# A change to a kernel

A Trainium2 kernel in Tile. Each change is traced through the code before it is run; then its result is given, and at the end why.

## The inputs

From the reference program:

~~~python
D_MODEL = 1024
BATCH = 1
SEQ = 256
DEPTH = 2
DEC_BATCH = 8
DEC_SEQ = 4
PAST_LEN = 1024
PAGE_SIZE = 128
N_BRANCH = 4
BRANCH_W = D_MODEL // 4
NORM_EPS = 1e-6
A_BLOCKS = 4
A_BLOCK_W = BRANCH_W // A_BLOCKS
A_CONV_W = 4
A_C = 8.0
B_HEAD = 64
B_HEADS = BRANCH_W // B_HEAD
B_DECAY_LORA = 64
B_AAA_LORA = 64
B_GATE_LORA = 128
B_GN_EPS = 64e-5
B_SPLITS = (BRANCH_W, BRANCH_W, BRANCH_W, B_DECAY_LORA, B_AAA_LORA, B_GATE_LORA)
B_COLS = BRANCH_W * 3 + B_DECAY_LORA + B_AAA_LORA + B_GATE_LORA
C_HEADS = 4
C_EXPAND = 128
C_VDIM = BRANCH_W // C_HEADS
C_FDIM = C_HEADS * C_EXPAND
C_CHUNK = 64
D_HEADS = 4
D_HEAD = BRANCH_W // D_HEADS
D_PATTERNS = ((128, 1), (512, 4), (2048, 16))
D_WIN_MAX = 2048
D_QBLOCK = 128
ROPE_THETA = 10000.0
NEG_INF = -1e30
D_FF = 3 * D_MODEL
FFN_CONV_W = 3
N_IN = 2 * BRANCH_W + B_COLS + 2 * C_FDIM + 5 * BRANCH_W + N_BRANCH * D_MODEL
kernel_name = 'hybrid_rglru_rwkv7_hgrn2_dilated_step'
~~~

The reference program's inputs, by name, type and shape:

~~~text
x_prompt: float32 [1, 256, 1024]
x_sample: float32 [8, 4, 1024]
state_a_h: float32 [2, 8, 256]
state_a_conv: float32 [2, 8, 3, 256]
state_b_wkv: float32 [2, 8, 4, 64, 64]
state_b_shift: float32 [2, 8, 1024]
state_c_s: float32 [2, 8, 4, 128, 64]
cache_d_k: float32 [2, 8, 1024, 4, 64]
cache_d_v: float32 [2, 8, 1024, 4, 64]
state_ffn_conv: float32 [2, 8, 2, 3072]
norm1_g: float32 [2, 1024]
w_in: float32 [2, 1024, 7936]
a_conv_w: float32 [2, 4, 256]
a_conv_b: float32 [2, 256]
a_gx_w: float32 [2, 4, 64, 64]
a_gx_b: float32 [2, 256]
a_ga_w: float32 [2, 4, 64, 64]
a_ga_b: float32 [2, 256]
a_lambda: float32 [2, 256]
b_mu: float32 [2, 1024]
b_w0: float32 [2, 256]
b_w2: float32 [2, 64, 256]
b_a0: float32 [2, 256]
b_a2: float32 [2, 64, 256]
b_g2: float32 [2, 128, 256]
b_k_k: float32 [2, 256]
b_k_a: float32 [2, 256]
b_r_k: float32 [2, 4, 64]
b_ln_w: float32 [2, 256]
b_ln_b: float32 [2, 256]
c_lb: float32 [2, 512]
c_norm_g: float32 [2, 64]
w_branch: float32 [2, 4, 256, 1024]
w_out: float32 [2, 1024, 1024]
norm2_g: float32 [2, 1024]
ffn_w_gate: float32 [2, 1024, 3072]
ffn_w_up: float32 [2, 1024, 3072]
ffn_conv_w: float32 [2, 3, 3072]
ffn_conv_b: float32 [2, 3072]
ffn_w_down: float32 [2, 3072, 1024]
final_norm_g: float32 [1024]
~~~

## The kernel

This version passes the check below. Parts that the changes do not touch are left out, as marked.

~~~python
from contextlib import ExitStack
import numpy as np
import concourse.bass as bass
import concourse.tile as tile
from concourse import mybir
from concourse._compat import with_exitstack
F32 = mybir.dt.float32
F32R = mybir.dt.float32r
U8 = mybir.dt.uint8
AF = mybir.ActivationFunctionType
ALU = mybir.AluOpType
AX = mybir.AxisListType
PSUM = bass.MemoryType.PSUM
ADD, SUB, MUL, MAX = ALU.add, ALU.subtract, ALU.mult, ALU.max
P = 128
DM = 1024
KT = DM // P
TP = 256
NB = 8
TS = 4
NS = NB * TS
N = TP + NS
L = 2
NF = 24
EPS = 1e-6
GN_EPS = 64e-5
WDEC = float(np.exp(-0.5)) * 0.5
TINY = 2.0 ** -60
NEG = -1e30
PARAMS = [
# ... lines 31 to 34 left out
POFF, NPV = {}, 0
# ... lines 36 to 38 left out
CONSTS = [
# ... lines 40 to 43 left out
COFF, NCST = {}, 0
# ... lines 45 to 47 left out
MASKS = [("u1", 64), ("u2", 64), ("u4", 64), ("u8", 64), ("u16", 64), ("u32", 64),
         ("b1", 32), ("l2", 32), ("l4", 32), ("l8", 32), ("l16", 32), ("s1d", 32), ("us", 128), ("ui", 128),
         ("sus", 32), ("sui", 32), ("s1", 32), ("s2", 32), ("sdg", 32)]
MOFF, NMSK = {}, 0
# ... lines 52 to 54 left out
def _constants():
    c = np.zeros((P, NCST), np.float32)
    more = {}
    def put(name, v):
        c[:, COFF[name]:COFF[name] + v.shape[1]] = v
# ... lines 60 to 62 left out
    put("id4", np.tile(np.eye(32), (4, 1)))
# ... lines 64 to 67 left out
    put("rst", np.tile(r, (P, 1)))
    def bias(d):
        n = (d <= 128).astype(int) + ((d % 4 == 0) & (d <= 512)) + ((d % 16 == 0) & (d <= 2048))
        n = np.where(d >= 0, n, 0)
        return np.where(n > 0, np.log(np.maximum(n, 1)), NEG)
# ... lines 73 to 82 left out
    more["rope"] = np.tile(np.stack([np.cos(ang), np.sin(ang)], axis=1), (4, 1, 1))
    put("vexp", (np.arange(NB)[None] == ((i % NS) // TS)[:, None]).astype(np.float32))
    m = np.zeros((P, NMSK), np.float32)
    def putm(name, v):
        m[:, MOFF[name]:MOFF[name] + v.shape[1]] = v
    s, t = i[:, None] % 64, np.arange(64)[None]
    for w in (1, 2, 4, 8, 16, 32):
        def half(a, b):
            return (a // (2 * w) == b // (2 * w)) & (a % (2 * w) < w) & (b % (2 * w) >= w)
# ... lines 92 to 100 left out
    same = s // TS == t // TS
# ... lines 102 to 108 left out
def dkeys():
    p = np.arange(512)
    return np.concatenate([p[p % 16 < 4], np.arange(512, 1024)])
TAGS = {"w": (4096, 3), "h": (4096, 3), "l": (4096, 3), "th": (1152, 8), "tp": (1152, 24), "y": (1152, 5), "yb": (1152, 4),
        "tmp": (1152, 4), "rs": (1152, 1), "a": (1280, 10), "b": (1152, 20), "kb": (2048, 10), "c2": (2688, 10), "kc": (2048, 7),
        "sm": (512, 8)}
BANKS = {"pm": 3, "xb": 2, "xc": 3}
GAP = {"B": 2, "S": 0, "C": 1, "D": 1, "E": 3}
STEPS = 4
PROJ = {"A": (2, 3, 0, 1),
# ... lines 119 to 121 left out
ORDER = "pA pB pC g0 g2 pD g1 g3"
@with_exitstack
def trunk(ctx, tc, I, O):
    nc = tc.nc
    V, G, S = nc.vector, nc.gpsimd, nc.scalar
    cp = ctx.enter_context(tc.tile_pool(name="cp", bufs=1))
    sb = ctx.enter_context(tc.tile_pool(name="sb", bufs=1))
    ps = ctx.enter_context(tc.tile_pool(name="ps", bufs=1, space=PSUM))
    uid = [0]
    def nm(s):
        uid[0] += 1
        return f"{s}{uid[0]}"
    def R(shape, tag, dt=F32):
        size, bufs = TAGS[tag]
        assert int(np.prod(shape[1:])) * 4 <= size, (shape, tag)
        return sb.tile(shape, dt, name=nm(tag), tag=tag, bufs=bufs)
    def T(tag, w=N, dt=F32):
        return R([P, w], tag, dt)
    def X(tag):
        return ps.tile([P, 512], F32, name=nm(tag), tag=tag, bufs=BANKS[tag])
    def fl(t):
        return t.rearrange("p a b -> p (a b)")
    def mm(o, a, b, start=True, stop=True):
        return nc.tensor.matmul(o, a, b, start=start, stop=stop)
    def tr(o, i):
        nc.tensor.transpose(o, i, ident)
    def act(o, i, f, **kw):
        S.activation(o, i, f, **kw)
    def lnexp():
        load = tc.keep_in_program_order(S.preload_act_table_set("natural_log_exp_and_others"))
        return tc.issue_after(load.ins)
    def tt(e, o, a, b, op):
        e.tensor_tensor(o, a, b, op)
    def stt(o, a, s, b, op0, op1):
        V.scalar_tensor_tensor(o, a, s, b, op0, op1)
    def ts(o, a, s1, op0, s2=None, op1=None, e=None):
        if op1 is None:
            (e or V).tensor_scalar(o, a, s1, None, op0)
        else:
            (e or V).tensor_scalar(o, a, s1, s2, op0, op1)
    def bc(ap, axis, shape):
        return ap.unsqueeze(axis).to_broadcast(shape)
    x = cp.tile([P, KT, N], F32, name="x")
    pv = cp.tile([P, L, NPV], F32, name="pv")
    cst = cp.tile([P, NCST], F32, name="cst")
    msk = cp.tile([P, NMSK], U8, name="msk")
# ... lines 168 to 170 left out
    for dst, src, k in ((x, I["xT"], 0), (early, I["w1"][0, 2], 0), (x, I["xT"], 2), (x, I["xT"], 4),
                        (early, I["w1"][0, 2], 4), (x, I["xT"], 6)):
        k = slice(k, k + (2 if dst is x else 4))
        nc.sync.dma_start(dst[:, k], src[:, k])
    ones = cp.tile([P, P], F32, name="ones")
    V.memset(ones, 1.0)
    rones = cp.tile([P, P], F32R, name="rones")
    V.tensor_copy(rones, ones)
    few = cp.tile([P, 4], F32, name="few")
# ... lines 180 to 182 left out
    def load_constants():
        nc.gpsimd.dma_start(cst, I["cst"])
        t = R([P, 2, P], "c2")
        nc.gpsimd.dma_start(t, I["blk"])
        act(blk, t, AF.Copy)
        for a in range(0, NMSK, 640):
            b = min(a + 640, NMSK)
            t = T("c2", b - a)
            nc.gpsimd.dma_start(t, I["msk"][:, a:b])
            G.tensor_copy(msk[:, a:b], t)
    def C(name, a=0, b=None):
        w = dict(CONSTS)[name]
        return cst[:, COFF[name] + a:COFF[name] + (w if b is None else b)]
    def M(name):
        return msk[:, MOFF[name]:MOFF[name] + dict(MASKS)[name]]
    def Mn(name, n):
        return bc(M(name), 1, [P, n, dict(MASKS)[name]])
    ident = C("ident")
    blk = cp.tile([P, 2, P], F32R, name="blk")
    bones, cent = blk[:, 0], blk[:, 1]
    qb = cp.tile([P, 2, 8, 32], F32, name="qb")
    qn = cp.tile([P, 2, P], F32, name="qn")
    zs = cp.tile([P, 5, NS], F32, name="zs")
    for t in (qb, qn, zs):
        G.memset(t, 0.0)
    der = cp.tile([P, L, 32], F32, name="der")
    DOFF = {n: 2 * i for i, n in enumerate(["hgx", "hga", "sn", "sp", "hw0", "ha0", "ka5", "ka1"])}
    DOFF.update(lb=16, om=20, no=24)
    def pcol(l, name, j=0):
        o = POFF[name] + j
        return pv[:, l, o:o + 1]
    def dcol(l, name, j=0):
        o = DOFF[name] + j
        return der[:, l, o:o + 1]
    def pgrp(name, n):
        return pv[:, :, POFF[name]:POFF[name] + n]
    def dgrp(name, n):
        return der[:, :, DOFF[name]:DOFF[name] + n]
    def derive():
# ... lines 222 to 224 left out
        lam = cp.tile([P, 8, L, 2], F32, name="lam")
# ... lines 226 to 241 left out
        lbt = cp.tile([P, 5, 4], F32, name="lbt")
# ... lines 243 to 258 left out
    def chunk(src, raw=None):
        n = (raw if src is None else src).shape[1]
        if raw is None:
            raw = R([P, n, P], "w")
            nc.sync.dma_start(raw, src)
        hi, lo = R([P, n, P], "h", F32R), R([P, n, P], "l", F32R)
        act(hi, raw, AF.Copy)
        tt(V, lo, raw, hi, SUB)
        return hi, lo
    def prod(o, w, k0, acts, start=True, stop=True):
        hi, lo = w
        n = len(acts)
        for i, (ah, al) in enumerate(acts):
            k = k0 + i
            mm(o, hi[:, k], ah, start=start and i == 0, stop=False)
            mm(o, hi[:, k], al, start=False, stop=False)
            mm(o, lo[:, k], ah, start=False, stop=stop and i == n - 1)
    turn = [0]
    def PM(free=False):
        turn[0] += 1
        return X("xc" if free and turn[0] % 2 else "pm")[:, :N]
    def split(tags, src, scale=None, eng=None):
        h, lo = tags() if callable(tags) else (T(tags, dt=F32R), T(tags, dt=F32R))
        if scale is None:
            act(h, src, AF.Copy)
            tt(eng or V, lo, src, h, SUB)
        else:
            act(h, src, AF.Copy, scale=scale)
            stt(lo, src, scale, h, MUL, SUB)
        return h, lo
    def exact(o, m, src, tag, eng=None):
        h, lo = split(tag, src, eng=eng)
        mm(o, m, h, stop=False)
        mm(o, m, lo, start=False)
    def square_sum(last=False):
        p = X("xc")[:, :N]
        acc = None
        table = lnexp()
        for k in range(KT):
            q = T("tmp")
            if k < KT - 1:
                tt(G, q, x[:, k], x[:, k], MUL)
            else:
                act(q, x[:, k], AF.Square)
            if acc is not None and (k < KT - 1 or not last):
                tt(G, q, q, acc, ADD)
            acc = q
            if last and k >= KT - 2:
                mm(p, ones, q, start=k == KT - 2, stop=k == KT - 1)
        if not last:
            exact(p, rones, acc, "tmp")
        r = T("rs")
        with table:
            act(r, p, AF.Ln, scale=1.0 / DM, bias=eps)
            act(r, r, AF.Exp, scale=-0.5)
        return r
    def norm(gname, l):
        return scaled(gname, l), square_sum()
    def scaled(gname, l):
        return [split("tp", x[:, k], scale=pcol(l, gname, k)) for k in range(KT)]
    def side_by_side(srcs, acts, first):
        ws = [chunk(s) for s in srcs]
        outs = [PM(True) for _ in srcs]
        for k, part in ((0, acts[:first]), (first, acts[first:])):
            for o, w in zip(outs, ws):
                prod(o, w, k, part, start=k == 0, stop=k > 0)
        return outs
    def first_norm():
        pin = tc.keep_in_program_order
        tp = [[T("tp", dt=F32R) for _ in range(2)] for _ in range(KT)]
        w = [R([P, KT, P], t, F32R) for t in "hl"]
        p = X("xc")[:, :N]
        def parts(k):
            c = pcol(0, "n1", k)
            pin(S.activation(tp[k][0], x[:, k], AF.Copy, scale=c))
            pin(V.scalar_tensor_tensor(tp[k][1], x[:, k], c, tp[k][0], MUL, SUB))
        def weights(h):
            pin(S.activation(w[0][:, h], early[:, h], AF.Copy))
            pin(V.tensor_tensor(w[1][:, h], early[:, h], w[0][:, h], SUB))
        def squares(k):
            q, q2 = T("tmp"), T("tmp")
            pin(S.activation(q, x[:, k], AF.Square))
            pin(V.tensor_tensor(q2, x[:, k + 1], x[:, k + 1], MUL))
            late = pin(V.tensor_tensor(q, q, q2, ADD))
            mm(p, ones, q, start=k == 0, stop=k == KT - 2)
            return late
        squares(0)
        parts(0)
        parts(1)
        weights(slice(0, 4))
        parts(2)
        parts(3)
        squares(2)
        weights(slice(4, 8))
        parts(4)
        parts(5)
        squares(4)
        parts(6)
        parts(7)
        late = squares(6)
        r = T("rs")
        pin(S.activation(r, p, AF.Ln, scale=1.0 / DM, bias=eps))
        late2 = pin(S.activation(r, r, AF.Exp, scale=-0.5))
        return [tuple(t) for t in tp], r, w, (late.ins, late2.ins)
    def sv(ap):
        return ap[:, TP:N].rearrange("p (b t) -> p b t", t=TS)
    def need(cols, j):
        while j not in cols:
            yield "wait"
        return cols.pop(j)
    def rows(h):
        return slice(64 * (h % 2), 64 * (h % 2) + 64)
    def hr(h):
        return slice(NS * h, NS * h + NS)
    def branch_a(l, cols, rs, ys):
        st = R([P, 2, NB, 4], "sm")
        G.dma_start(st, I["sa"][l])
        gw = R([P, 4, P], "kc")
        G.dma_start(gw, I["agw"][l])
        ho = R([P, 2, 1 + NB], "sm")
        co = R([P, 2, 1 + NB, 3], "sm")
        w = 312
        ge, ex = [], []
        for i in range(2):
            p = yield from need(cols, 2 + i)
            g = T("a")
            tt(V, g, p, rs, MUL)
            act(g, g, AF.Gelu_apprx_tanh)
            ge.append(g)
        for i in range(2):
            p = yield from need(cols, i)
            e = T("a", 315)
            es = e[:, 259:315].rearrange("p (b t) -> p b t", t=7)
            tt(V, e[:, 3:259], p[:, :TP], rs[:, :TP], MUL)
            tt(V, es[:, :, 3:7], sv(p), sv(rs), MUL)
            G.memset(e[:, 0:3], 0.0)
            G.tensor_copy(es[:, :, 0:3], st[:, i, :, 1:4])
            G.tensor_copy(co[:, i, 0], e[:, 256:259])
            G.tensor_copy(co[:, i, 1:], es[:, :, 4:7])
            ex.append(e)
        y, st2 = [], []
        for i in range(2):
            e = ex[i]
            xc = T("a", w)
            ts(xc, e[:, 0:w], pcol(l, "acw", i), MUL, pcol(l, "acb", i), ADD)
            for j in range(1, 4):
                stt(xc, e[:, j:j + w], pcol(l, "acw", 2 * j + i), xc, MUL, ADD)
            pg, pa = X("xc")[:, :w], X("xc")[:, :w]
            mm(pg, gw[:, i], xc)
            mm(pa, gw[:, 2 + i], xc)
            yield
            gx, ga = T("a", w), T("a", w)
            act(gx, pg, AF.Tanh, scale=0.5, bias=dcol(l, "hgx", i))
            act(ga, pa, AF.Tanh, scale=0.5, bias=dcol(l, "hga", i))
            a, tn = e[:, 0:w], T("a", w)
            act(tn, ga, AF.Tanh, scale=dcol(l, "sp", i), bias=dcol(l, "sp", i))
            act(a, ga, AF.Exp, scale=dcol(l, "sn", i), bias=dcol(l, "sn", i))
            stt(gx, gx, 1.0, xc, ADD, MUL)
            tt(G, ga, a, a, MUL)
            stt(tn, ga, 1.0, tn, ADD, MUL)
            ts(ga, tn, TINY, MAX)
            st2.append((xc, gx, ga, a, tn))
        for xc, gx, ga, a, tn in st2:
            act(ga, ga, AF.Ln)
        for xc, gx, ga, a, tn in st2:
            act(ga, ga, AF.Exp, scale=-0.5)
        for i, (xc, gx, ga, a, tn) in enumerate(st2):
            tt(G, tn, tn, ga, MUL)
            stt(gx, gx, 0.5, tn, MUL, MUL)
            a7 = a[:, 256:312].rearrange("p (b t) -> p b t", t=7)
            b7 = gx[:, 256:312].rearrange("p (b t) -> p b t", t=7)
            G.memset(a7[:, :, 2:3], 0.0)
            G.tensor_copy(b7[:, :, 2:3], st[:, i, :, 0:1])
            h = xc
            V.tensor_tensor_scan(h, a, gx, 0.0, MUL, ADD)
            h7 = h[:, 256:312].rearrange("p (b t) -> p b t", t=7)
            G.tensor_copy(ho[:, i, 0:1], h[:, 255:256])
            G.tensor_copy(ho[:, i, 1:].unsqueeze(2), h7[:, :, 6:7])
            yy = ge[i]
            tt(G, yy[:, :TP], h[:, :TP], yy[:, :TP], MUL)
            tt(G, sv(yy), h7[:, :, 3:7], sv(yy), MUL)
        nc.sync.dma_start(O["a_h"][l], ho)
        nc.sync.dma_start(O["a_conv"][l], co)
        for _ in range(12):
            yield
        for i in range(2):
            y.append(split("y", ge[i], eng=G))
            yield
        ys[0] = y
    def branch_b(l, cols, rs, ys_, spawn):
        sh = R([P, 8, NB], "sm")
        G.dma_start(sh, I["bsh"][l])
        lora = R([P, 2, 256], "kb")
        G.dma_start(lora, I["lora"][l])
        so = R([P, 8, 1 + NB], "sm")
        cm = {}
        for j in (6, 7, 2, 0, 4, 3, 1, 5):
            p = yield from need(cols, 10 + j)
            t, d = T("b"), T("b")
            tt(V, t, p, rs, MUL)
            t4 = sv(t)
            tt(G, d[:, 1:N], t[:, 0:N - 1], t[:, 1:N], SUB)
            ts(d[:, 0:1], t[:, 0:1], -1.0, MUL, e=G)
            tt(G, sv(d)[:, :, 0], sh[:, j], t4[:, :, 0], SUB)
            G.tensor_copy(so[:, j, 0:1], t[:, TP - 1:TP])
            G.tensor_copy(so[:, j, 1:], t4[:, :, TS - 1])
            stt(t, d, pcol(l, "mu", j), t, MUL, ADD)
            cm[j] = t
            if j == 6:
                act(t[0:64], t[0:64], AF.Tanh)
            elif j == 7:
                act(t, t, AF.Tanh, scale=0.5)
                ts(t, t, 0.5, MUL, 0.5, ADD)
        nc.sync.dma_start(O["b_shift"][l], so)
        r, k, v, wa, gl = [cm[0], cm[1]], [cm[2], cm[3]], [cm[4], cm[5]], cm[6], cm[7]
        at, rt, bt, kt, bv, elast = [], [], [], [], [], []
        lm = T("sm", 8)
        fac = T("sm", 8)
        els = R([P, 2, NB], "sm")
        pre = []
        for i in range(2):
            f = slice(i * P, (i + 1) * P)
            pw, pa = X("xb")[:, :N], X("xb")[:, :N]
            first = mm(pw, lora[0:64, 0, f], wa[0:64])
            with tc.issue_after(first.ins):
                mm(pa, lora[64:128, 0, f], wa[64:128])
            kk = T("b")
            act(kk, k[i], AF.Square, scale=pcol(l, "kk", i))
            yield
            lw, ta = T("b"), T("b")
            act(lw, pw, AF.Tanh, scale=0.5, bias=dcol(l, "hw0", i))
            act(ta, pa, AF.Tanh, scale=0.5, bias=dcol(l, "ha0", i))
            ts(lw, lw, -WDEC, MUL, -WDEC, ADD)
            lc = T("b")
            V.tensor_tensor_scan(lc, C("rst"), lw, 0.0, MUL, ADD)
            tt(G, lw, lc, lw, SUB)
            pre.append([lw, ta, lc, kk])
        for i in range(2):
            pn = X("xb")[:, :N]
            exact(pn, bones, pre[i][3], "b")
            yield
            ts(pre[i][3], pn, 1e-24, MAX, float(2 ** 20), MUL)
        for q in pre:
            act(q[3], q[3], AF.Ln)
        for q in pre:
            act(q[3], q[3], AF.Exp, scale=-0.5, bias=ln2x10)
        for i in range(2):
            lw, ta, lc, kk = pre[i]
            k2 = T("b")
            stt(kk, k[i], pcol(l, "kk", i), kk, MUL, MUL)
            ts(k2, ta, dcol(l, "ka5", i), MUL, dcol(l, "ka1", i), ADD)
            tt(G, k2, k2, k[i], MUL)
            b = T("b")
            stt(b, ta, 1.0, kk, ADD, MUL)
            ep, em = T("b"), T("b")
            for c in range(3):
                s = slice(c * P, c * P + P) if c < 2 else slice(TP, N)
                kn, kp = {}, {}
                if c < 2:
                    mid = lc[:, c * P + 63:c * P + 64]
                    n_ = lm[:, 2 * i + c:2 * i + c + 1]
                    ts(n_, mid, -1.0, MUL)
                    kn, kp = {"bias": n_}, {"bias": mid}
                act(ep[:, s], lc[:, s], AF.Exp, **kn)
                act(em[:, s], lc[:, s], AF.Exp, scale=-1.0, **kp)
                act(lw[:, s], lw[:, s], AF.Exp, **kn)
            tt(G, fac[:, 4 + i:5 + i], lc[:, 191:192], lc[:, 127:128], ADD)
            act(fac[:, 2 * i:2 * i + 1], fac[:, 4 + i:5 + i], AF.Exp, bias=lm[:, 2 * i:2 * i + 1])
            act(fac[:, 2 * i + 1:2 * i + 2], lc[:, 255:256], AF.Exp, bias=lm[:, 2 * i + 1:2 * i + 2])
            G.tensor_copy(els[:, i], sv(ep)[:, :, TS - 1])
            tt(V, ep, r[i], ep, MUL)
            stt(lw, kk, -1.0, lw, MUL, MUL)
            stt(b, b, 0.5, em, MUL, MUL)
            tt(G, em, k2, em, MUL)
            at.append(lw)
            rt.append(ep)
            bt.append(b)
            kt.append(em)
            rk = r[i]
            stt(rk, rk, pcol(l, "rk", i), k2, MUL, MUL)
            pb = X("xb")[:, :N]
            exact(pb, bones, rk, "b")
            yield
            tt(V, rk, pb, v[i], MUL)
            bv.append(rk)
        py = [T("b"), T("b")]
        done = []
        def samples():
            sc = slice(TP, N)
            p = X("xb")
            for n, (a, q) in enumerate(((bt, at), (kt, at), (bt, rt), (kt, rt))):
                for h in range(4):
                    mm(p[hr(h), n * NS:(n + 1) * NS], a[h // 2][rows(h), sc], q[h // 2][rows(h), sc])
            for h in range(4):
                mm(p[hr(h), P:P + 64], v[h // 2][rows(h), sc], ident[rows(h), rows(h)])
            yield
            abT, Y, Xi, t1 = (T("sm", NS) for _ in range(4))
            act(abT, p[:, :NS], AF.Copy)
            G.memset(Y, 0.0)
            V.copy_predicated(Y, M("sdg"), ones[:, :NS])
            V.copy_predicated(Y, M("s1"), abT)
            V.transpose(Xi, Y)
            for n, mk in enumerate(("sus", "sui", "sui")):
                V.copy_predicated(zs[:, n], M(mk), p[:, (n + 1) * NS:(n + 2) * NS])
            stk = T("b", 192)
            vh = stk[:, P:192]
            act(vh, p[:, P:192], AF.Copy)
            p = X("xb")
            for h in range(4):
                i, z = h // 2, 64 * (h % 2)
                one = ident[rows(h), rows(h)]
                mm(p[z:z + NS, i * 64:i * 64 + 64], bt[i][rows(h), sc], one)
                mm(p[z + NS:z + 64, i * 64:i * 64 + 64], kt[i][rows(h), sc], one)
            act(stk[:, :P], p[:, :P], AF.Copy)
            uv = R([P, 2, 64], "sm")
            for h in range(4):
                z = 64 * (h % 2) + NS
                G.tensor_copy(uv[z:z + NS, h // 2], vh[hr(h)])
            p = X("xb")
            for h in range(4):
                mm(p[hr(h), :NS], abT[hr(h)], Xi[hr(h)])
            yield
            act(t1, p[:, :NS], AF.Copy)
            p = X("xb")
            for h in range(4):
                mm(p[hr(h), :NS], t1[hr(h)], Y[hr(h)])
            yield
            V.copy_predicated(Y, M("s2"), p[:, :NS])
            s0 = [R([P, NB, 64], "kb") for _ in range(2)]
            for i in range(2):
                nc.sync.dma_start(s0[i], I["bs0"][l, :, i])
            sar = []
            for src in (at, rt):
                p = X("xb")
                for h in range(4):
                    mm(p[hr(h)], src[h // 2][rows(h), sc], s0[h // 2][rows(h)].rearrange("p b v -> p (b v)"))
                yield
                own, t = R([P, NB, 64], "kb"), T("sm", 64)
                tt(V, own, p.rearrange("p (b v) -> p b v", b=NB), bc(C("vexp"), 2, [P, NB, 64]), MUL)
                V.tensor_reduce(t, own.rearrange("p b v -> p v b"), AX.X, ADD)
                sar.append(t)
            p = X("xb")
            for h in range(4):
                mm(p[hr(h), :64], zs[hr(h), 0], vh[hr(h)])
            yield
            rr, u = T("sm", 64), T("sm", 64)
            tt(V, rr, p[:, :64], sar[0], ADD)
            p = X("xb")
            for h in range(4):
                mm(p[hr(h), :64], Y[hr(h)], rr[hr(h)])
            yield
            act(u, p[:, :64], AF.Copy)
            for h in range(4):
                z = 64 * (h % 2)
                G.tensor_copy(uv[z:z + NS, h // 2], u[hr(h)])
            for i in range(2):
                p = X("xb")
                for n, a in enumerate((vh, sar[1], u)):
                    for h in (2 * i, 2 * i + 1):
                        b = (zs[hr(h), 2], ident[hr(h), hr(h)], zs[hr(h), 1])[n]
                        mm(p[rows(h), :NS], a[hr(h)], b, start=n == 0, stop=n == 2)
                act(py[i][:, sc], p[:, :NS], AF.Copy)
            yield
            for i in range(2):
                ue = R([P, NB, 64], "kb")
                tt(G, ue, bc(uv[:, i], 1, [P, NB, 64]), bc(C("vexp"), 2, [P, NB, 64]), MUL)
                p = X("xb")
                for z in range(2):
                    mm(p[rows(z)], stk[rows(z), i * 64:i * 64 + 64], ue[rows(z)].rearrange("p b v -> p (b v)"))
                yield
                tt(V, s0[i], p.rearrange("p (b v) -> p b v", b=NB), s0[i], ADD)
                tt(G, s0[i], s0[i], bc(els[:, i], 2, [P, NB, 64]), MUL)
                nc.sync.dma_start(O["b_wkv_s"][l, :, i], s0[i])
            done.append(True)
        spawn(samples())
        def scores(a, q):
            ps_ = [X("xb"), X("xb")]
            for i in range(2):
                for c in range(2):
                    z, s = 2 * i + c, slice(c * P, c * P + P)
                    for h in range(2):
                        mm(ps_[h][:, z * P:(z + 1) * P], a[i][rows(h), s], q[i][rows(h), s])
            return [p.rearrange("p (a b) -> p a b", a=4) for p in ps_]
        ab, abo = (R([P, 8, 64], "kb") for _ in range(2))
        sab = scores(bt, at)
        yield
        for h, p in enumerate(sab):
            o = slice(4 * h, 4 * h + 4)
            for r in (0, 64):
                act(ab[r:r + 32, o], p[r:r + 32, :, r:r + 64], AF.Copy)
                act(ab[r + 32:r + 64, o, 0:32], p[r + 32:r + 64, :, r + 32:r + 64], AF.Copy)
            act(abo[0:64, o], p[0:64, :, 64:128], AF.Copy)
        Y4, X4 = (T("b", 256).rearrange("p (a b) -> p a b", a=8) for _ in range(2))
        G.tensor_copy(Y4, bc(C("id4"), 1, [P, 8, 32]))
        V.copy_predicated(Y4, Mn("b1", 8), ab[:, :, 0:32])
        V.transpose(fl(X4), fl(Y4))
        tk = [[None] * 3 for _ in range(2)]
        for pair in (((0, bt, 0), (0, kt, 1)), ((0, v, 2), (1, v, 2)), ((1, bt, 0), (1, kt, 1))):
            p = X("xb")
            for n, (i, src, _) in enumerate(pair):
                for c in range(2):
                    tr(p[:, (2 * n + c) * P:(2 * n + c + 1) * P], src[i][:, c * P:(c + 1) * P])
            yield
            for n, (i, _, m) in enumerate(pair):
                tk[i][m] = T("b", 256)
                act(tk[i][m], p[:, n * TP:(n + 1) * TP], AF.Copy)
        def blocks(a, b, half=(0, 1), to=None):
            p = X("xb")
            for z in range(8):
                for r in half:
                    mm(p[rows(r if to is None else to), z * 64:z * 64 + 64], a[rows(r), z], b[rows(r), z])
            return p.rearrange("p (a b) -> p a b", a=8)
        def quads(a, b, to=(0, 1, 2, 3), src=(0, 1, 2, 3)):
            p = X("xb")
            for z in range(8):
                for k, o in zip(src, to):
                    k, o = slice(32 * k, 32 * k + 32), slice(32 * o, 32 * o + 32)
                    mm(p[o, z * 32:z * 32 + 32], a[k, z], b[k, z])
            return p[:, :256].rearrange("p (a b) -> p a b", a=8)
        for m in (2, 4, 8, 16):
            p = quads(ab[:, :, 0:32], X4)
            yield
            t1 = R([P, 8, 32], "kb")
            act(t1, p, AF.Copy)
            p = quads(Y4, t1)
            yield
            V.copy_predicated(X4, Mn(f"l{m}", 8), p)
            V.transpose(fl(Y4), fl(X4))
        Y, Xi = R([P, 8, 64], "kb"), R([P, 8, 64], "kb")
        G.memset(Y, 0.0)
        G.memset(Xi[0:64], 0.0)
        p = quads(ab[:, :, 32:64], X4, (1, 3), (0, 2))
        yield
        t1 = R([P, 8, 32], "kb")
        for o in (slice(32, 64), slice(96, 128)):
            act(t1[o], p[o], AF.Copy)
        for k in range(4):
            o = slice(32 * k, 32 * k + 32)
            G.tensor_copy(Y[o, :, 32 * (k % 2):32 * (k % 2) + 32], Y4[o])
            if k < 2:
                G.tensor_copy(Xi[o, :, 32 * k:32 * k + 32], X4[o])
        p, p2 = quads(t1, Y4, (0, 2), (1, 3)), quads(Y4, t1, (1,), (1,))
        yield
        act(Y[0:32, :, 32:64], p[0:32], AF.Copy)
        V.tensor_copy(Y[64:96, :, 32:64], p[64:96])
        act(Xi[32:64, :, 0:32], p2[32:64], AF.Copy)
        p = blocks(abo, Xi, (0,), 1)
        yield
        t1, Z = R([P, 8, 64], "kb"), R([P, 8, 64], "kb")
        act(t1[64:128], p[64:128], AF.Copy)
        G.tensor_copy(Z[64:128], Y[64:128])
        p = blocks(t1, Y, (1,), 0)
        yield
        act(Z[0:64], p[0:64], AF.Copy)
        G.memset(Y[64:128], 0.0)
        zz = [[], []]
        for a, q, mk in ((kt, at, "us"), (bt, rt, "ui"), (kt, rt, "ui")):
            pair = scores(a, q)
            yield
            for h, p in enumerate(pair):
                z = R([P, 4, P], "kb")
                G.memset(z, 0.0)
                V.copy_predicated(z, Mn(mk, 4), p)
                zz[h].append(z)
        def hc(h):
            return slice(64 * h, 64 * h + 64)
        st = None
        for c in range(2):
            s = slice(c * P, c * P + P)
            p = X("xb")
            if c:
                for i in range(2):
                    mm(p[:, i * P:(i + 1) * P], at[i][:, s], st[:, i], start=i == 0, stop=False)
            for i in range(2):
                for h in range(2):
                    mm(p[:, i * P + 64 * h:i * P + 64 * h + 64], zz[h][0][:, 2 * i + c],
                       tk[i][2][:, c * P + 64 * h:c * P + 64 * h + 64], start=c == 0, stop=c == 0 or i + h == 2)
            yield
            rr = T("b", 256)
            act(rr, p[:, :256], AF.Copy)
            p = X("xb")
            for i in range(2):
                for h in range(2):
                    z, o = 4 * h + 2 * i + c, slice(i * P + 64 * h, i * P + 64 * h + 64)
                    mm(p[0:64, o], Y[:, z], rr[:, o])
                    mm(p[64:128, o], Z[:, z], rr[:, o])
            yield
            u = R([P, 2, P], "b")
            act(fl(u), p[:, :256], AF.Copy)
            p = X("xb")
            for i in range(2):
                for m in (1, 0):
                    for h in range(2):
                        o, tc_ = p[rows(h), i * 64:i * 64 + 64], slice(c * P + 64 * h, c * P + 64 * h + 64)
                        mm(o, tk[i][m][:, tc_], tk[i][2][:, tc_] if m else u[:, i, hc(h)], start=m == 1, stop=m == 0)
            yield
            if c == 0:
                nst = R([P, 2, P], "b")
                G.memset(nst, 0.0)
                for i in range(2):
                    for h in range(2):
                        act(nst[rows(h), i, hc(h)], p[rows(h), i * 64:i * 64 + 64], AF.Copy,
                            scale=fac[rows(h), 2 * i:2 * i + 1])
            else:
                nst = R([P, 2, 64], "sm")
                for h in range(2):
                    tt(V, nst[rows(h)], p[rows(h), :P].rearrange("p (i v) -> p i v", i=2), st[rows(h), :, hc(h)], ADD)
                for i in range(2):
                    ts(nst[:, i], nst[:, i], fac[:, 2 * i + 1:2 * i + 2], MUL)
                nc.sync.dma_start(O["b_wkv_p"][l], nst)
            p = X("xb")
            for i in range(2):
                if c:
                    mm(p[:, i * P:(i + 1) * P], st[:, i], rt[i][:, s], start=True, stop=False)
                for m in (2, 1):
                    for h in range(2):
                        o, tc_ = p[rows(h), i * P:(i + 1) * P], slice(c * P + 64 * h, c * P + 64 * h + 64)
                        mm(o, tk[i][2][:, tc_] if m == 2 else u[:, i, hc(h)], zz[h][m][:, 2 * i + c],
                           start=c == 0 and m == 2, stop=m == 1)
            yield
            for i in range(2):
                act(py[i][:, s], p[:, i * P:(i + 1) * P], AF.Copy)
            st = nst
        while not done:
            yield "wait"
        out, sqs = [], []
        for i in range(2):
            p = X("xb")[:, :N]
            exact(p, cent, py[i], "b")
            yield
            sq, yc = T("b"), py[i]
            act(sq, p, AF.Square)
            act(yc, p, AF.Copy)
            sqs.append(sq)
        for i in range(2):
            p = X("xb")[:, :N]
            exact(p, bones, sqs[i], "b")
            yield
            act(sqs[i], p, AF.Ln, scale=1.0 / 64, bias=gneps)
        for sq in sqs:
            act(sq, sq, AF.Exp, scale=-0.5)
        for i in range(2):
            sq, yc = sqs[i], py[i]
            stt(yc, yc, pcol(l, "lnw", i), sq, MUL, MUL)
            stt(yc, yc, pcol(l, "lnb", i), bv[i], ADD, ADD)
            p = X("xb")[:, :N]
            mm(p, lora[:, 1, i * P:(i + 1) * P], gl)
            yield
            tt(V, yc, yc, p, MUL)
            out.append(split("yb", yc, eng=G))
        ys_[1] = out
    def branch_c(l, i, cols, rs, ys):
        W2, PW = 2 * N, 2 * TP
        def pr(t, h):
            return t[:, h * TP:(h + 1) * TP]
        def sa(t, h):
            return t[:, PW + h * NS:PW + (h + 1) * NS]
        fq = []
        for js in (22, 18):
            t = T("c2", W2)
            for h in range(2):
                p = yield from need(cols, js + 2 * i + h)
                tt(V, pr(t, h), p[:, :TP], rs[:, :TP], MUL)
                tt(V, sa(t, h), p[:, TP:N], rs[:, TP:N], MUL)
            fq.append(t)
        vg = []
        for js in (26, 28):
            p = yield from need(cols, js + i)
            t = T("a")
            tt(V, t, p, rs, MUL)
            vg.append(t)
        (f, q), (v, cg) = fq, vg
        ts(f, f, -44.0, MAX)
        k, tot = T("c2", W2), T("c2", 552)
        ys.setdefault("c1", []).append(i)
        while len(ys["c1"]) < 2:
            yield "wait"
        act(f, f, AF.Exp, scale=-1.0)
        yield
        act(f, f, AF.Ln, bias=1.0)
        act(f, f, AF.Exp, scale=-1.0)
        yield
        g = f
        for h in range(2):
            n = 2 * i + h
            for part in (pr, sa):
                act(part(k, h), part(f, h), AF.Identity, scale=dcol(l, "no", n), bias=dcol(l, "om", n))
                ts(part(g, h), part(f, h), dcol(l, "om", n), MUL, dcol(l, "lb", n), ADD)
        yield
        att = R([P, 4, 64], "kc")
        G.memset(att, 0.0)
        zi = zs[0:64, 3 + i]
        def level_out(*levels):
            p = X("xc")
            for n, (sk, sq, _, smask) in enumerate(levels):
                for c in range(2):
                    for h in range(2):
                        z = 4 * n + 2 * c + h
                        for r in range(2):
                            cs = slice(h * TP + c * P + 64 * r, h * TP + c * P + 64 * r + 64)
                            mm(p[rows(r), z * 64:z * 64 + 64], sk[:, cs], sq[:, cs])
                if smask is not None:
                    mm(p[0:64, 256:320], sk[:, PW:], sq[:, PW:])
            yield
            for n, (_, _, mask, smask) in enumerate(levels):
                V.copy_predicated(att, Mn(mask, 4), p[:, n * 256:(n + 1) * 256].rearrange("p (a b) -> p a b", a=4))
                if smask is not None:
                    for h in range(2):
                        V.copy_predicated(zi[hr(h)], M(smask)[hr(h)], p[hr(h), 256 + NS * h:256 + NS * (h + 1)])
        def ev(t, w=W2):
            return t[:, :w].rearrange("p (x m) -> p x m", m=2)[:, :, 0]
        def od(t, w=W2):
            return t[:, :w].rearrange("p (x m) -> p x m", m=2)[:, :, 1]
        sk = T("c2", W2)
        act(ev(sk), ev(k), AF.Copy)
        V.reciprocal(od(sk), od(g))
        tt(V, od(sk), od(sk), od(k), MUL)
        tt(V, od(q), od(q), od(g), MUL)
        yield from level_out((sk, q, "u1", "s1d"))
        q2 = q.rearrange("p (x m) -> p x m", m=2)
        tt(V, q2, q2, bc(ev(g), 2, [P, N, 2]), MUL)
        tt(V, ev(k), ev(k), od(g), MUL)
        t_ = tot[:, 0:N]
        tt(G, t_, ev(g), od(g), MUL)
        o = N
        for m in (2, 4, 8, 16, 32):
            yield from level_out((k, q, f"u{m}", f"s{m}" if m == 2 else None))
            w = W2 if m == 2 else PW
            nb = w // (2 * m)
            first, second = ev(t_, 2 * nb), od(t_, 2 * nb)
            kb, qb_ = (t[:, :w].rearrange("p (x m) -> p x m", m=2 * m) for t in (k, q))
            tt(V, kb[:, :, :m], kb[:, :, :m], bc(second, 2, [P, nb, m]), MUL)
            tt(V, qb_[:, :, m:], qb_[:, :, m:], bc(first, 2, [P, nb, m]), MUL)
            t_ = tot[:, o:o + nb]
            tt(G, t_, first, second, MUL)
            if m == 2:
                tsam = t_[:, 128:144]
            o += nb
        kh, qh = k, q
        el = T("sm", 32)
        G.tensor_copy(el[:, 0:8], t_)
        G.tensor_copy(el[:, 8:24], tsam)
        elr = el[:, 0:8].rearrange("p (h c) -> p h c", c=4)
        els = el[:, 8:24].rearrange("p (h b) -> p h b", h=2)
        def c64(t):
            return t[:, :PW].rearrange("p (h c m) -> p h c m", c=4, m=64)
        p = X("xc")
        for c in range(2):
            for h in range(2):
                z = 2 * c + h
                mm(p[0:64, z * 64:z * 64 + 64], c64(kh)[:, h, 2 * c], c64(qh)[:, h, 2 * c + 1])
        yield
        ato = R([P, 4, P], "kc")
        G.memset(ato[64:128, :, 0:64], 0.0)
        G.tensor_copy(ato[0:64, :, 0:64], att[0:64])
        G.tensor_copy(ato[64:128, :, 64:P], att[64:128])
        act(ato[0:64, :, 64:P], p[0:64, :256].rearrange("p (z m) -> p z m", z=4), AF.Copy)
        for t, c, z in ((kh, 0, 1), (qh, 3, 2)):
            tt(G, c64(t)[:, :, c], c64(t)[:, :, c], elr[:, :, z:z + 1].to_broadcast([P, 2, 64]), MUL)
        p = X("xc")
        for h in range(2):
            mm(p[:, h * P:(h + 1) * P], kh[:, h * TP:h * TP + P], qh[:, h * TP + P:(h + 1) * TP])
        yield
        a01 = R([P, 2, P], "kc")
        act(fl(a01), p[:, :256], AF.Copy)
        tt(G, el[:, 24:26], elr[:, :, 2], elr[:, :, 3], MUL)
        tt(G, c64(kh)[:, :, 2], c64(kh)[:, :, 2], elr[:, :, 3:4].to_broadcast([P, 2, 64]), MUL)
        for c in range(2):
            tt(G, c64(kh)[:, :, c], c64(kh)[:, :, c], bc(el[:, 24:26], 2, [P, 2, 64]), MUL)
        p = X("xc")
        for c in range(3):
            o = min(c * P, N - P)
            tr(p[:, c * P:(c + 1) * P], v[:, o:o + P])
        yield
        vt = T("a", 320)
        act(vt[:, :256], p[:, :256], AF.Copy)
        for h in range(2):
            act(vt[hr(h), 256:], p[96:128, 256 + 64 * h:320 + 64 * h], AF.Copy)
        vts = vt[0:64, 256:320]
        p = X("xc")
        for c in range(2):
            for h in range(2):
                z = 2 * c + h
                tr(p[:, z * P:(z + 1) * P], kh[:, h * TP + c * P:h * TP + (c + 1) * P])
        yield
        kt = R([P, 4, P], "kc")
        act(fl(kt), p, AF.Copy)
        p = X("xc")
        for h in range(2):
            for c in range(2):
                mm(p[:, h * 64:(h + 1) * 64], kt[:, 2 * c + h], vt[:, c * P + h * 64:c * P + (h + 1) * 64],
                   start=c == 0, stop=c == 1)
        yield
        stp = T("sm", P)
        act(stp, p[:, :P], AF.Copy)
        nc.sync.dma_start(O["c_s_p"][l, :, 2 * i:2 * i + 2].rearrange("p h v -> p (h v)"), stp)
        p = X("xc")
        for o_, c, m, start, stop in ((0, 0, ato, True, True), (P, 0, a01, True, False), (P, 1, ato, False, True)):
            for h in range(2):
                mm(p[rows(h), o_:o_ + P], vt[:, c * P + h * 64:c * P + (h + 1) * 64], m[:, 2 * c + h], start=start, stop=stop)
        yield
        o = T("a")
        act(o[:, :TP], p[:, :TP], AF.Copy)
        s0 = []
        for h in range(2):
            t = R([P, NB, 64], "kc")
            nc.sync.dma_start(t, I["cs0"][l, :, 2 * i + h])
            s0.append(t)
        p = X("xc")
        for h in range(2):
            mm(p[rows(h)], qh[:, PW:], s0[h].rearrange("p b v -> p (b v)"))
        yield
# ... lines 971 to 994 left out
        for h in range(2):
# ... lines 996 to 1001 left out
            tt(V, s0[h], s0[h], p.rearrange("p (b v) -> p b v", b=NB), ADD)
            nc.sync.dma_start(O["c_s_s"][l, :, 2 * i + h], s0[h])
        sq = T("a")
        act(sq, o, AF.Square)
# ... lines 1006 to 1017 left out
    def branch_d(l, cols, rs, ys, spawn):
# ... lines 1019 to 1042 left out
        for src in rot:
            t = R([P, 2, TP], "kc")
            for i in range(2):
                for z in range(2):
                    nc.sync.dma_start(t[64 * z:64 * z + 32, i], src[0][64 * i + 32 * z:64 * i + 32 * z + 32, :TP])
                    nc.sync.dma_start(t[64 * z + 32:64 * z + 64, i], src[1][64 * i + 32 * z:64 * i + 32 * z + 32, :TP])
            stk.append(t)
        qs, ks_ = stk
# ... lines 1051 to 1056 left out
        for i in range(2):
            nc.sync.dma_start(O["d_k"][l, i], k[i])
            nc.sync.dma_start(O["d_v"][l, i], v[i])
        for j in range(2):
            for h in range(4):
# ... lines 1062 to 1068 left out
        def load_k(n):
            for g in range(4):
                kcs.append(T("c2", 640))
                nc.sync.dma_start(kcs[-1], I["kc"][l, 2 * g + n // 2, :, n % 2])
        def load_v(n):
            for g in range(4):
                vcs.append(R([P, 5, P], "c2"))
                nc.sync.dma_start(vcs[-1], I["vc"][l, 2 * g + n // 2, :, n % 2])
        load_k(0)
        load_k(1)
# ... lines 1079 to 1097 left out
            def quarter(g):
                return slice(32 * g, 32 * g + 32)
# ... lines 1100 to 1163 left out
        def scores(i):
            ps_ = [X("xc")[:, :384] for _ in range(2)]
            for lo, q0, w in ((0, 0, P), (P, P, TP)):
                for z, p in enumerate(ps_):
                    mm(p[:, lo:lo + w], qs[rows(z), i, q0:q0 + P], ks_[rows(z), i, :w])
            return ps_
        def softmax(p):
            e = R([P, 3, P], "kc")
            den, nmx = T("sm", 2), T("sm", 2)
            stt(fl(e), p, 0.125, fl(dbp), MUL, ADD)
            parts = ((0, e[:, 0]), (1, fl(e[:, 1:])))
            for n, er in parts:
                V.tensor_reduce(nmx[:, n:n + 1], er, AX.X, MAX, negate=True)
                act(er, er, AF.Exp, bias=nmx[:, n:n + 1], accum_out=den[:, n:n + 1])
            V.reciprocal(den, den)
            for n, er in parts:
                ts(er, er, den[:, n:n + 1], MUL)
            return e
# ... lines 1182 to 1212 left out
    for l in range(L):
# ... lines 1214 to 1224 left out
        slot = [0]
# ... lines 1226 to 1241 left out
        def unit(o, w, k0, acts, step=3):
            n = len(acts)
            for a in range(0, n, step):
                prod(o, w, k0 + a, acts[a:a + step], start=a == 0, stop=a + step >= n)
                mix()
# ... lines 1247 to 1254 left out
        def ahead():
            if srcs:
                ready.append(chunk(srcs.pop(0)))
        def weights():
            if not ready:
                ahead()
            w = ready.pop(0)
            ahead()
            return w
        def proj(j):
# ... lines 1265 to 1274 left out
            if (l, j) == (0, 2):
                with tc.issue_after(late[0]), tc.issue_after(late[1]):
                    derive()
        def gates(n):
# ... lines 1279 to 1343 left out
        def hparts():
            n = len(hm)
            if n < 10:
                return T("b", dt=F32R), T("b", dt=F32R)
            if n < 19:
                t = R([P, 2, N], "c2", F32R)
                return t[:, 0], t[:, 1]
            return T("kb", dt=F32R), T("kb", dt=F32R)
        for j in range(NF):
            if begun:
# ... lines 1354 to 1379 left out
            hm.append(split(hparts, h, eng=G))
        nc.sync.dma_start(O["f_conv"][l], fo)
        for m in range(KT):
            o = PM(True)
# ... lines 1384 to 1391 left out
    for k in range(KT):
        if k < KT - 1:
            tt(G if k in (1, 3, 5) else V, fin[k], fin[k], rs, MUL)
        else:
            stt(fin[k], x[:, k], pcol(0, "nf", k), rs, MUL, MUL)
        (nc.sync if k % 2 == 0 else nc.scalar).dma_start(O["yT"][:, k], fin[k])
OUTS = {
    "yT": (P, KT, N), "a_h": (L, P, 2, 1 + NB), "a_conv": (L, P, 2, 1 + NB, 3),
# ... lines 1400 to 1403 left out
def pack(inp):
# ... lines 1405 to 1408 left out
    def kpc(w, cols):
        return w.reshape(L, w.shape[1] // P, P, cols // P, P).transpose(0, 3, 2, 1, 4)
# ... lines 1411 to 1423 left out
    def fm(v):
        return v.reshape(L, -1, P).transpose(2, 0, 1)
    parts = {
# ... lines 1427 to 1430 left out
        "cng": fm(np.tile(a["c_norm_g"], (1, 4))), "fcw": fm(a["ffn_conv_w"]), "fcb": fm(a["ffn_conv_b"]),
# ... lines 1432 to 1442 left out
    f["agw"] = gw
    f["lora"] = np.stack([np.concatenate([a["b_w2"], a["b_a2"]], axis=1), a["b_g2"]], axis=2)
    f["bsh"] = a["state_b_shift"].reshape(L, NB, 8, P).transpose(0, 3, 2, 1)
    f["bs0"] = a["state_b_wkv"].reshape(L, NB, 2, 2, 64, 64).transpose(0, 3, 5, 2, 1, 4).reshape(L, P, 2, NB, 64)
# ... lines 1447 to 1472 left out
def kernel(**inputs):
# ... lines 1474 to 1476 left out
    arrays, I, O = {}, {}, {}
    for name, v in pack(inputs).items():
        arrays[f"in_{name}"] = v
        I[name] = nc.dram_tensor(f"in_{name}", v.shape, mybir.dt.from_np(v.dtype), kind="ExternalInput").ap()
    for name, shape in OUTS.items():
        O[name] = nc.dram_tensor(f"out_{name}", shape, F32, kind="ExternalOutput").ap()
    with tile.TileContext(nc, schedule_with_timeline_sim=True) as tc:
        trunk(tc, I, O)
    r = _run(nc, [arrays], core_ids=[0])
    return unpack({name: np.asarray(r.results[0][f"out_{name}"]) for name in OUTS})
~~~

## The check

Each version is built for the chip and then run in the instruction-level simulator with its race detector on. The run must end, and the outputs must be finite and agree with the reference within bounds. A version can fail by a data race, a semaphore race, a deadlock, NaN or inf, wrong values, a read of memory that it has not written, or a refusal by the build. The simulator fills memory that was never written with NaN and refuses most reads of bytes that still belong to an earlier tile. Tile gives a tile its slot at its first write; tiles of one tag take their slots in the order in which the code first writes them, while other ready work may be reordered; a deadlock over slots is found when the kernel is built. The race detector takes semaphore waits and drains, with what follows from them, as order. Queue order serves between TensorE's matmuls and transposes, except in the row-tile case below; on another engine it does not order a compute instruction's write after an earlier compute instruction's read, whatever the distance. It also counts as data races, when nothing orders them, two engines on one PSUM bank and 32-partition quadrant, reads included; two matmuls from different row tiles of one tiling mode into one bank and quadrant; and two Pool instructions in which different Q7 cores both read or both write the same 16 partitions, the cores being counted from each operand's start partition. A wait on an engine's compute instruction covers its earlier compute instructions. Most reads of SBUF or PSUM bytes last written under another tensor's name are refused, padding included.

## Change 1, to the kernel above

~~~diff
--- before.py
+++ after.py
@@ -448,8 +448,10 @@
     def branch_b(l, cols, rs, ys_, spawn):
         sh = R([P, 8, NB], "sm")
         G.dma_start(sh, I["bsh"][l])
-        lora = R([P, 2, 256], "kb")
-        G.dma_start(lora, I["lora"][l])
+        lz = R([P, 2, 256], "kb")
+        for n in range(2):
+            G.memset(lz[64 * (1 - n):64 * (2 - n), n], 0.0)
+            G.dma_start(lz[64 * n:64 * (n + 1), n], I["lora"][l, 64 * n:64 * (n + 1), 0])
         so = R([P, 8, 1 + NB], "sm")
         cm = {}
         for j in (6, 7, 2, 0, 4, 3, 1, 5):
@@ -479,9 +481,8 @@
         for i in range(2):
             f = slice(i * P, (i + 1) * P)
             pw, pa = X("xb")[:, :N], X("xb")[:, :N]
-            first = mm(pw, lora[0:64, 0, f], wa[0:64])
-            with tc.issue_after(first.ins):
-                mm(pa, lora[64:128, 0, f], wa[64:128])
+            mm(pw, lz[:, 0, f], wa)
+            mm(pa, lz[:, 1, f], wa)
             kk = T("b")
             act(kk, k[i], AF.Square, scale=pcol(l, "kk", i))
             yield
@@ -781,6 +782,8 @@
             st = nst
         while not done:
             yield "wait"
+        lora = T("b", 256)
+        nc.sync.dma_start(lora, I["lora"][l, :, 1])
         out, sqs = [], []
         for i in range(2):
             p = X("xb")[:, :N]
@@ -802,7 +805,7 @@
             stt(yc, yc, pcol(l, "lnw", i), sq, MUL, MUL)
             stt(yc, yc, pcol(l, "lnb", i), bv[i], ADD, ADD)
             p = X("xb")[:, :N]
-            mm(p, lora[:, 1, i * P:(i + 1) * P], gl)
+            mm(p, lora[:, i * P:(i + 1) * P], gl)
             yield
             tt(V, yc, yc, p, MUL)
             out.append(split("yb", yc, eng=G))
~~~

### Trace

1. The diff, hunk by hunk.
 - Hunk 1: the tile `lora` ([P,2,256], tag "kb", one Pool-queue DMA) becomes `lz`, same shape and tag, filled by two Pool memsets and two Pool-queue DMAs of 64 partitions each.
 - Hunk 2: the two 64-row matmuls into `pw` and `pa` (tag "xb") become 128-row matmuls, and the `issue_after` edge goes.
 - Hunk 3: a new tile `lora = T("b", 256)`, filled by `nc.sync.dma_start(lora, I["lora"][l, :, 1])` after the wait for `done`.
 - Hunk 4: the gate matmul reads `lora[:, i * P:(i + 1) * P]`, without the plane index.

2. Coverage of `lz`.
 - Trip n=0: `G.memset(lz[64:128, 0], 0.0)` and a DMA into `lz[0:64, 0]` from `I["lora"][l, 0:64, 0]`.
 - Trip n=1: `G.memset(lz[0:64, 1], 0.0)` and a DMA into `lz[64:128, 1]` from `I["lora"][l, 64:128, 0]`.
 - The four writes are disjoint, and together they cover 128 partitions by 2 planes by 256 columns. Each is 64×256 on both sides. No byte is left holding an older tenant's data.

3. Are the source rows right? `pack` stacks `[concatenate([b_w2, b_a2], axis=1), b_g2]` on axis 2, giving [L,128,2,256]. Plane 0 holds w2 in rows 0–63 and a2 in rows 64–127. So plane 0 of `lz` is w2 over zeros, and plane 1 is zeros over a2. The old code used `lora[0:64, 0, f]` and `lora[64:128, 0, f]`, which are the same rows.

4. Arithmetic of `mm(pw, lz[:, 0, f], wa)`. `wa` is `cm[6]`, a [P,288] tile. `tt(V, t, p, rs, MUL)` and `stt(t, d, pcol(l, "mu", j), t, MUL, ADD)` write all of it, then Tanh rewrites rows 0–63. Could a zero weight meet NaN? `d` would have to be unwritten somewhere: columns 1..287 come from the shifted subtraction, column 0 from the `-1.0` scale, and the sample starts are overwritten with `sh[:, j]`. Everything is finite, so the added terms are zeros. `pw` gets w2 times tanh rows and `pa` gets a2 times raw rows, as before.

5. PE and PSUM. Output is [128,288] fp32, 1152 bytes, inside a 2 KiB bank; K is 128 and each stationary slice is 128 columns. `pw` and `pa` hold two separate "xb" tiles, and two live tiles never share a bank. Does losing `issue_after` open a collision? The earlier pair ran on row tiles 0–63 and 64–127; the new pair each uses the whole array, so there are no two row tiles left in that pair. Each matmul has start and stop set, so it overwrites its own bank. The two need no mutual order, and Tile tracks the ACT reads of each.

6. Pool writes of `lz`. Counting cores from the start partition, the memset at 64 puts core 0 on partitions 64–79, where a full-height Pool write would use core 4. Inside `lz` the two memsets touch different halves and different planes, so they share no bytes. For shared bytes, the remaining question is the previous tenant of the slot.
 - Layer 0: `lz` is the first "kb" tile in `branch_b`; the printed lines show no earlier "kb" tenant.
 - Layer 1: `hparts` gives "kb" tiles for `len(hm)` 19 to 23, five pairs, ten tiles over ten slots. The low halves are written by Pool from partition 0 (`split(hparts, h, eng=G)`). They are operands of the down-projection; those lines are left out, but `prod` reads both halves by matmul. The slot's release depends on all accessors, so the memset waits on a PE instruction that itself waited for the Pool write.
 That chain orders different cores without leaning on Pool queue order, which the Trainium skill warns is not a barrier between cores.

7. After `lz`. Its last readers are the i=1 matmuls. The next "kb" tenants are written by ACT or Pool after a release that depends on those PE reads; the reads in turn waited for the memsets and DMAs. The slot returns earlier than the old `lora`'s did, so "kb" pressure only falls.

8. The new "b" tile. T("b",256) takes 1024 bytes of the 1152-byte slot, so the pool's size does not change. Its source `I["lora"][l, :, 1]` is [128,256], which matches. Both matmuls read columns 0–127 and 128–255, all written by the DMA under that name. An SP DMA from DRAM to SBUF is legal, with no cast.

9. Can a "b" slot be short? There are 20.
 - The earlier peak in the `pre` loop: r, k, v and gl are 7 tiles, the two `pre` rows are 8, and `k2`, `b`, `ep`, `em` make 19.
 - At the new DMA, tiles with later uses are `gl`, two `bv`, two `py`: 5. `lora` makes 6, `split` adds 2, `sqs` adds 2, about 10; a second split pair still in flight makes 12.
 - Tiles of `tk`, `at`, `rt`, `bt`, `kt`, `u`, `st` have had their last use written by then, and `while not done` puts the body of `samples` earlier too.
 - Layer-end `hparts` takes all 20 "b" slots, but `lora` has its last reader in the i=1 gate matmul, written before.
 No cycle over slots appears. Part of branch D is left out; any "b" use there would also have had to fit beside the peak of 19.

10. Can the SP queue stall for ever on this DMA? For its slot it waits on releases of tiles whose accessors precede it in code. None of those accessors reads something a later SP DMA brings, since the branch's own `s0` loads come earlier in `samples`. A delay to weight loads behind it costs time only.

11. Names. The old uses of `lora` are replaced or re-sliced, and no closure reads it. `first` has no other reader, and the loop name `n` is rebound wherever it is used later. The gate product `mm(p, lora[:, i * P:(i + 1) * P], gl)` gets plane 1, b_g2, which the DMA loads; `gl` stays live in `cm[7]`.

12. Weighing. No fault was found. The riskiest new access is the full-height read of `lz` with its zeroed halves; `G.memset(lz[64 * (1 - n):64 * (2 - n), n], 0.0)` closes it, since it writes exactly the half that each DMA leaves. The second risk, the late "b" slot, is closed by the count of about 12 against 20. The forecast is that the version should pass.

Verdict before the run: it passes the check (chance of passing: 93 in 100).

### Result

The version passed the check.

## Why change 1 passed

A near version deadlocked:

~~~text
DeadlockException: Deadlock detected!
Tile xb233_1298 (needed by I-1299, InstMatmult from kernel.py::145) is waiting for a slot of tag 'xb' of pool 'ps' (bufs=2); all of that tag's slots are held by xb224_1242, xb230_1286.
Tile b184_1041 (needed by I-1293, InstActivation from kernel.py::149) is waiting for a slot of tag 'b' of pool 'sb' (bufs=20); all of that tag's slots are held by b101_608, b119_728, b133_802, b145_847, b162_923, b163_925, b164_926, b173_986, b174_988, b175_989, b183_1040, b194_1104, b198_1136, b199_1137, b209_1189, b210_1191, b222_1238, b223_1240, b39_183, b89_526.
[cut]
~~~

From that version to this one:

~~~diff
--- before.py
+++ after.py
@@ -449,9 +449,8 @@
         sh = R([P, 8, NB], "sm")
         G.dma_start(sh, I["bsh"][l])
-        lora, lz = T("b", 256), R([P, 2, 256], "kb")
+        lz = R([P, 2, 256], "kb")
         for n in range(2):
             G.memset(lz[64 * (1 - n):64 * (2 - n), n], 0.0)
             G.dma_start(lz[64 * n:64 * (n + 1), n], I["lora"][l, 64 * n:64 * (n + 1), 0])
-        G.dma_start(lora, I["lora"][l, :, 1])
         so = R([P, 8, 1 + NB], "sm")
         cm = {}
@@ -784,4 +783,6 @@
         while not done:
             yield "wait"
+        lora = T("b", 256)
+        nc.sync.dma_start(lora, I["lora"][l, :, 1])
         out, sqs = [], []
         for i in range(2):
~~~

The tightest place is tag "b" with its 20 slots, while `samples` and the transposes of branch B overlap. The near version wrote a "b" tile `lora` at the start of the branch and read it only in the final gate product.

Its message lists 20 held tiles. They likely are `lora` (b39), `gl`, two `bv`, eight tiles of `at`, `rt`, `bt` and `kt`, `py[0]` (b183), `stk` (b194), `Y4` and `X4`, and four `tk`. The waiting b184 is then `py[1]`, written by `act(py[i][:, sc], p[:, :NS], AF.Copy)`.

That copy is likely what must empty bank xb230. The other bank, xb224, likely holds the third transpose pair, whose `tk` copies follow `py[1]` in first-write order. The matmul wanting xb233 is likely the first `quads` product: the third pair's two `tk` tiles and their copies fit the two names and four numbers between I-1293 and xb233_1298. The `ue` product, the last reader of `stk`, then comes later still. So no "b" slot and no bank comes free.

In the passing version `lora = T("b", 256)` is written after `while not done:`, when those tiles, except `gl`, the two `bv` and `py`, have had their last use in code order. Without `lora`, the same list is 19, and `py[1]` takes the twentieth slot. The rule, from the check's statement and Tile, is that a slot is taken at the first write, in code order, and held until every accessor is done.

On a chip. No chip run of this version is shown, and a pass in the simulator leaves that open.

The trace in hindsight. The forecast was right. Step 9 decided it, by counting the late `lora` beside the few tiles that still had later uses.

False in step 9: "The earlier peak in the `pre` loop ... make 19". The `pre` sum is 19, but it is not the peak: the message's 20 holders less `lora` leave 19, and `py[1]` needs a twentieth, with two more `tk` still to come. On the trace's figure the near version would have fitted.

False in step 7: "The next "kb" tenants are written by ACT or Pool". `s0` is written by an SP DMA and `own` by VectorE; the release still covers them.

The pass settles the doubt over "b" use in the left-out lines of branch D. Steps 6 and 9 touched left-out lines and said so.

To carry over. When a change adds a long-lived tile to a shared tag, count that tag's holders at each overlap of a spawned generator with its parent between first write and last read, PSUM banks included. Moving the first write to just before the use can remove the cycle.
